# A change to a kernel

A Trainium2 kernel in raw Bass. Each change is traced through the code before it is run; then its result is given, and at the end why.

## The inputs

From the reference program:

~~~python
D_MODEL = 1024
BATCH = 1
SEQ = 1024
DEPTH = 1
CHUNK = 64
D_MLSTM = D_MODEL // 2
D_POOL = D_MODEL - D_MLSTM
N_HEADS = 4
HEAD_DIM = D_MLSTM // N_HEADS
CONV_WIDTH = 4
POOL_WINDOWS = (2, 4, 8, 16)
N_POOL_GROUPS = len(POOL_WINDOWS)
POOL_GROUP_DIM = D_POOL // N_POOL_GROUPS
N_EXPERT_GROUPS = 4
EXPERTS_PER_GROUP = 8
N_EXPERTS = N_EXPERT_GROUPS * EXPERTS_PER_GROUP
TOP_K = 2
D_EXPERT = D_MODEL // 2
MOE_BLOCK = 128
EPS = 1e-6
COL_U = 0
COL_V = COL_U + D_MLSTM
COL_O = COL_V + D_MLSTM
COL_I = COL_O + D_MLSTM
COL_F = COL_I + N_HEADS
COL_P = COL_F + N_HEADS
IN_COLS = COL_P + D_POOL
N_MIXERS = 3
N_HEADS_2 = 16
HEAD_DIM_2 = D_MODEL // N_HEADS_2
Q_BLOCK = 128
SG_CHUNK = 128
SG_WIDTH = D_MODEL
SG_GROUPS = 8
SG_GROUP_DIM = SG_WIDTH // SG_GROUPS
CONV_WIDTH_2 = 31
D_FF = 4 * D_MODEL
N_A = (DEPTH + 2) // N_MIXERS
N_B = (DEPTH + 1) // N_MIXERS
N_C = DEPTH // N_MIXERS
_drawn_inputs = setup_inputs
def setup_inputs(seed=0):
    out = dict(first_inputs(seed))
    for name, value in second_inputs(seed + 1).items():
        if name != "x":
            out[name + "_2"] = value
    return out
def setup_inputs(seed=0):
    import zlib
    import numpy as np
    out = dict(_drawn_inputs(seed))
    spreads = {}
    factors = {'b_igate': 200.0,
     'mlstm_norm_g': 3.845,
     'b_pool': 3.77,
     'b_router_group': 4.393,
     'b_router_expert': 4.141,
     'final_g': 2.733,
     'norm_mix_2': 7.982,
     'fox_q_norm_2': 8.0,
     'fox_k_norm_2': 8.0,
     'norm_mlp_2': 8.0}
    for name, (base, spread) in spreads.items():
        noise = np.random.default_rng([zlib.crc32(name.encode()), seed]).standard_normal(out[name].shape)
        drawn = base * np.exp(spread * noise) if base else spread * noise
        out[name] = jnp.asarray(drawn.astype(out[name].dtype))
    for name, factor in factors.items():
        out[name] = (out[name] * factor).astype(out[name].dtype)
    return out
~~~

## The kernel

This version passes the check below. Parts that the changes do not touch are left out, as marked.

~~~python
from contextlib import ExitStack
import concourse.bass as bass
from concourse import mybir
F32 = mybir.dt.float32
F32R = mybir.dt.float32r
I32 = mybir.dt.int32
U32 = mybir.dt.uint32
BF16 = mybir.dt.bfloat16
ALU = mybir.AluOpType
ACT = mybir.ActivationFunctionType
X = mybir.AxisListType.X
P = 128
S = 1024
D = 1024
TT = S // P
KT = D // P
HALF = 512
EPS = 1e-6
SHIFT_A, SCALE_A, GATE_A, SHIFT_F, SCALE_F, GATE_F = range(6)
NEG = -3.0e38
HM = 4
POOL_PAD = 16
CW = 4
NE = 32
EG = 4
# ... lines 26 to 29 left out
MAXB = S * 2 // P + NE
HF = 16
DH = 64
PAIRS = HF // 2
FF = 4096
FB = FF // HALF
def build(nc, a, out):
    top = ExitStack()
    with top:
        def sbuf(ctx, name, shape, dt=F32):
            return ctx.enter_context(nc.sbuf_tensor(name, shape, dt))
        sems = []
        def phase(f, *more, free=True):
            def sem(name):
                sems.append(nc.alloc_semaphore(name))
                return sems[-1]
# ... lines 46 to 50 left out
        psum = top.enter_context(nc.psum_tensor("psum", [P, 8, HALF], F32))
        bank = [psum[:, i, :] for i in range(8)]
# ... lines 53 to 72 left out
def mixer(nc, a, sbuf, sem, psum, bank, ident, ones, mhalf, mods, x1_dram, moe_dram):
# ... lines 74 to 76 left out
    with ExitStack() as ctx:
# ... lines 78 to 221 left out
                    def square(t):
                        act.wait_ge(s_x[t % 4], 16 * (t // 4 + 1))
                        if t >= 1:
                            act.wait_ge(s_sq, t)
                        act.activation(sq[:], xr[:, t % 4, :], ACT.Square, accum_out=stat[:, t, 0:1]).then_inc(s_sq, 1)
# ... lines 227 to 441 left out
        NC_ = TT
        with ExitStack() as c2:
# ... lines 444 to 469 left out
            with ExitStack() as c3:
                ps2 = sbuf(c3, "pool_sums", [P, 2, POOL_PAD + S])
                fix = sbuf(c3, "pool_fix", [P, HM, 16])
                with nc.Block() as block:
# ... lines 474 to 536 left out
                    def _(act):
# ... lines 538 to 567 left out
                        for g in range(HM):
                            for hf in range(2):
                                act.wait_ge(pm, 2 * g + hf + 1)
                                act.activation(yT[:, HM + g, hf * HALF:(hf + 1) * HALF], bank[2 + hf][:], ACT.Identity,
                                               bias=pcol[:, 28 + g:29 + g]).then_inc(pe_v, 1)
# ... lines 573 to 615 left out
            with ExitStack() as c3:
# ... lines 617 to 631 left out
                steps = [(c, h) for c in range(NC_) for h in range(HM)]
                N = len(steps)
                s_zf, s_zd = sem("r_zeros"), sem("r_zeros_stored")
                with nc.Block() as block:
# ... lines 636 to 672 left out
                    def _(act):
# ... lines 674 to 683 left out
                        for i in range(N):
# ... lines 685 to 687 left out
                            act.activation(hsq[:, i % 2, :], num[:, i % 2, 0:P], ACT.Square, scale=cst[:, i % 2, 1:2],
                                           accum_out=cst[:, i % 2, 2:3]).then_inc(s_sq, 1)
# ... lines 690 to 700 left out
                    def _(dve):
# ... lines 702 to 707 left out
                        def weigh(i):
                            dve.wait_ge(s_de, i + 1)
                            dve.wait_ge(s_qk, i + 1)
                            if i >= 2:
                                dve.wait_ge(s_ni, i - 1)
                            dve.tensor_tensor(st[:, i % 2, :], bank[i % 2][:, 0:P], de[:, i % 2, :], ALU.mult).then_inc(s_st, 1)
                        def normed(i):
                            b = i % 2
                            dve.wait_ge(s_rs, i + 1)
                            dve.scalar_tensor_tensor(cst[:, b, 5:6], cst[:, b, 4:5], float(P) ** 0.5, cst[:, b, 1:2],
                                                     ALU.mult, ALU.mult).then_inc(s_cf, 1)
                            dve.wait_ge(s_cf, i + 1)
                            if i >= 2:
                                dve.wait_ge(s_tr, i - 1)
                            dve.tensor_scalar(hn[:, b, :], num[:, b, 0:P], cst[:, b, 5:6], None, ALU.mult).then_inc(s_hn, 1)
# ... lines 723 to 768 left out
        with ExitStack() as c2:
# ... lines 770 to 781 left out
            s_yh, s_yl, s_wh, s_wl, s_us, w_m, w_t, w_x = [sem("o_" + n) for n in
                ("y_high", "y_low", "w_high", "w_low", "w_used", "mm", "gated", "residual")]
            steps = [(hf, k) for hf in range(2) for k in range(KT)]
# ... lines 785 to 860 left out
def moe(nc, a, sbuf, sem, psum, bank, ident, ones, mhalf, mods, x1_dram, normed_dram, slots_dram, moe_dram, x2_out):
    NG = EG + NE
    with ExitStack() as ctx:
# ... lines 864 to 866 left out
        slots = sbuf(ctx, "slots", [P, MAXB + 1], I32)
        bexp = sbuf(ctx, "block_expert", [1, MAXB], I32)
        npair = sbuf(ctx, "block_pairs", [1, 1], I32)
        logits = sbuf(ctx, "logits", [P, TT, NG])
        stat = sbuf(ctx, "moe_stat", [P, TT, 2])
        WE = KT * DE
# ... lines 873 to 879 left out
        with ExitStack() as c2:
# ... lines 881 to 886 left out
            scale = sbuf(c2, "moe_scale", [P, D])
# ... lines 888 to 892 left out
            with nc.Block() as block:
# ... lines 894 to 925 left out
                def _(dve):
# ... lines 927 to 929 left out
                    def normed(t):
                        dve.wait_ge(s_rs, t + 1)
                        if t >= 2:
                            dve.wait_ge(s_tr, 2 * (t - 1))
                            dve.wait_ge(s_st[t % 2], 16 * (t // 2))
                        dve.scalar_tensor_tensor(xn[:, t % 2, :], x1[:, t, :], stat[:, t, 1:2], gain[:], ALU.mult, ALU.mult).then_inc(s_sc, 1)
                        dve.wait_ge(s_sc, t + 1)
                        dve.tensor_tensor(xn[:, t % 2, :], xn[:, t % 2, :], shift[:], ALU.add).then_inc(s_xn, 1)
# ... lines 938 to 974 left out
        with ExitStack() as c2:
# ... lines 976 to 998 left out
            nb = sbuf(c2, "expert_blocks", [P, NE])
# ... lines 1000 to 1014 left out
            s_c, s_ex, s_m, s_rk, s_ch, s_sl, s_z, s_sc, s_ld = [sem("t_" + n) for n in
# ... lines 1016 to 1141 left out
        with ExitStack() as c2:
            wh = sbuf(c2, "w_high", [P, 2, WE], F32R)
            wl = sbuf(c2, "w_low", [P, 2, WE], F32R)
            xg = sbuf(c2, "gathered", [P, 2, D])
            hTh = sbuf(c2, "block_hT_high", [P, KT, P], F32R)
            hTl = sbuf(c2, "block_hT_low", [P, KT, P], F32R)
# ... lines 1148 to 1155 left out
            s_wh, s_wl, s_us = [sem("b_" + n) for n in ("w_high", "w_low", "w_used")]
# ... lines 1157 to 1160 left out
            HW_ = WE // 2
# ... lines 1162 to 1175 left out
            def split_high(act, kind, n, s, par, halves=(0, 1)):
                act.wait_ge(ld[kind], n * 16 + 16)
                for c in halves:
                    if not isinstance(s, int) or s >= 2:
                        act.wait_ge(s_us, s * 2 + (c - 3))
                    half = slice(c * HW_, (c + 1) * HW_)
                    act.activation(wh[:, par, half], raw[kind][:, half], ACT.Copy).then_inc(s_wh, 1)
            def split_low(dve, kind, s, par, halves=(0, 1)):
                for c in halves:
                    dve.wait_ge(s_wh, s * 2 + (c + 1))
                    half = slice(c * HW_, (c + 1) * HW_)
                    dve.tensor_tensor(wl[:, par, half], raw[kind][:, half], wh[:, par, half].bitcast(F32), ALU.subtract).then_inc(s_wl, 1)
            with nc.Block() as block:
# ... lines 1189 to 1240 left out
                def _(pe):
# ... lines 1242 to 1246 left out
                    def project(b, s, par):
                        w = (wh[:, par].rearrange("p (k n) -> p k n", k=KT), wl[:, par].rearrange("p (k n) -> p k n", k=KT))
                        for k in range(KT):
                            if k % 4 == 0:
                                pe.wait_ge(s_wl, s * 2 + (k // 4 + 1))
                            ins = split_mm(pe, b, (hTh[:, k, :], hTl[:, k, :]), (w[0][:, k, :], w[1][:, k, :]), k == 0, k == KT - 1)
                            if k % 4 == 3:
                                ins.then_inc(s_us, 1)
# ... lines 1255 to 1360 left out
        with ExitStack() as c2:
# ... lines 1362 to 1368 left out
            s_fg, s_a, s_b, s_m, s_y, s_sq, s_e, s_rs, s_o = [sem("e_" + n) for n in ("gain", "first", "second", "gated", "residual", "square", "eps", "rstd", "out")]
            s_g = [[sem(f"e_gather{k}{u}") for u in range(4)] for k in range(2)]
            s_st = [sem("e_store0"), sem("e_store1")]
            with nc.Block() as block:
# ... lines 1373 to 1382 left out
                def _(pool):
                    def root(t):
                        pool.wait_ge(s_sq, t + 1)
                        pool.tensor_scalar(stat[:, t, 0:1], stat[:, t, 0:1], 1.0 / D, EPS, ALU.mult, ALU.add).then_inc(s_e, 1)
                        pool.wait_ge(s_e, t + 1)
                        pool.tensor_tensor(stat[:, t, 1:2], stat[:, t, 0:1], mhalf[:], ALU.pow).then_inc(s_rs, 1)
# ... lines 1389 to 1400 left out
                def _(act):
                    def square(t):
                        act.wait_ge(s_y, t + 1)
                        if t >= 1:
                            act.wait_ge(s_sq, t)
                        act.activation(sq[:], x1[:, t, :], ACT.Square, accum_out=stat[:, t, 0:1]).then_inc(s_sq, 1)
# ... lines 1407 to 1435 left out
def split_mm(pe, out, stationary, moving, start, stop):
    (sh, sl), (mh, ml) = stationary, moving
    pe.matmul(out, sh, mh, start=start, stop=False)
    pe.matmul(out, sh, ml, start=False, stop=False)
    return pe.matmul(out, sl, mh, start=False, stop=stop)
def norm_turn(nc, ctx, tag, sbuf, sem, psum, ident, mhalf, gain_row, mods, scale_at, shift_at, hTh, hTl, src, src_dram, ahead=None):
# ... lines 1442 to 1445 left out
    scale = sbuf(ctx, tag + "_scale", [P, D])
    shift = sbuf(ctx, tag + "_shift", [P, D])
    s_ld = [sem(tag + "_load0"), sem(tag + "_load1")]
    s_sq, s_e, s_rs, s_sc, s_xn, s_tr, s_hi, s_lo, s_rows, s_gain = [sem(tag + "_" + n) for n in
# ... lines 1450 to 1453 left out
    with nc.Block() as block:
# ... lines 1455 to 1468 left out
        def _(act):
            def high(t):
                act.wait_ge(s_tr, t + 1)
                act.activation(hTh[:, :, t * P:(t + 1) * P], turned(t), ACT.Copy).then_inc(s_hi, 1)
            for t in range(TT):
                if src_dram is not None:
# ... lines 1475 to 1477 left out
                act.activation(sq[:], src[:, t % ring, :], ACT.Square, accum_out=stat[:, t, 0:1]).then_inc(s_sq, 1)
# ... lines 1479 to 1483 left out
        def _(pool):
            for t in range(TT):
# ... lines 1486 to 1488 left out
                pool.tensor_tensor(stat[:, t, 1:2], stat[:, t, 0:1], mhalf[:], ALU.pow).then_inc(s_rs, 1)
        @block.vector
        def _(dve):
            def normed(t):
                dve.wait_ge(s_rs, t + 1)
                if t >= 2:
                    dve.wait_ge(s_tr, t - 1)
                dve.scalar_tensor_tensor(xn[:, t % 2, :], src[:, t % ring, :], stat[:, t, 1:2], gain[:], ALU.mult, ALU.mult).then_inc(s_sc, 1)
                dve.wait_ge(s_sc, t + 1)
                dve.tensor_tensor(xn[:, t % 2, :], xn[:, t % 2, :], shift[:], ALU.add).then_inc(s_xn, 1)
            def low(t):
                dve.wait_ge(s_hi, t + 1)
                dve.tensor_tensor(hTl[:, :, t * P:(t + 1) * P], turned(t), hTh[:, :, t * P:(t + 1) * P].bitcast(F32), ALU.subtract).then_inc(s_lo, 1)
            dve.wait_ge(s_rows, 48)
            dve.scalar_tensor_tensor(gain[:], scale[:], 1.0, gain[:], ALU.add, ALU.mult).then_inc(s_gain, 1)
            dve.wait_ge(s_gain, 1)
            normed(0)
            for t in range(TT):
                if t + 1 < TT:
                    normed(t + 1)
                low(t)
        @block.tensor
        def _(pe):
            for t in range(TT):
                pe.wait_ge(s_xn, t + 1)
                if t >= 2:
                    pe.wait_ge(s_lo, t - 1)
# ... lines 1516 to 1518 left out
def attention(nc, a, sbuf, sem, psum, bank, ident, ones, mhalf, mods, x2_dram, f_dram, o_dram):
    w_pk = a["fox_w_in_2"][0].rearrange("(p k) n -> p k n", k=KT)
    with ExitStack() as outer:
        hTh = sbuf(outer, "fox_hT_high", [P, KT, S], F32R)
        hTl = sbuf(outer, "fox_hT_low", [P, KT, S], F32R)
        with ExitStack() as c2:
            xl = sbuf(c2, "fox_x_rows", [P, 2, D])
            norm_turn(nc, c2, "f", sbuf, sem, psum, ident, mhalf, a["norm_mix_2"], mods, 6 + SCALE_A, 6 + SHIFT_A, hTh, hTl, xl, x2_dram)
        with ExitStack() as c2:
# ... lines 1528 to 1532 left out
            s_z, s_wf, s_wh, s_wl, s_f, s_ch, s_st = [sem("v_" + n) for n in ("zeroed", "wforget", "high", "low", "frow", "chain", "stored")]
            with nc.Block() as block:
# ... lines 1535 to 1546 left out
                def _(pe):
                    pe.wait_ge(s_wl, 1)
                    for hf in range(2):
                        at = slice(hf * HALF, (hf + 1) * HALF)
                        for k in range(KT):
                            ins = split_mm(pe, bank[4 + hf], (wfh[:, k, :], wfl[:, k, :]), (hTh[:, k, at], hTl[:, k, at]), k == 0, k == KT - 1)
                        ins.then_inc(s_f, 1)
                @block.scalar
                def _(act):
                    act.wait_ge(s_wf, 32)
                    act.activation(wfh[:], wf[:], ACT.Copy).then_inc(s_wh, 1)
                    act.wait_ge(s_ch, 3)
                    act.activation(fr[:, 1, :], fr[:, 1, :], ACT.Exp, scale=-1.0).then_inc(s_ch, 1)
                    act.wait_ge(s_ch, 4)
                    act.activation(fr[:, 1, :], fr[:, 1, :], ACT.Ln, bias=1.0).then_inc(s_ch, 1)
                @block.vector
                def _(dve):
                    dve.wait_ge(s_wh, 1)
                    dve.tensor_tensor(wfl[:], wf[:], wfh[:].bitcast(F32), ALU.subtract).then_inc(s_wl, 1)
# ... lines 1566 to 1574 left out
        with ExitStack() as c2:
            W3 = 3 * P
            QUADS = TT // 2
            NG = PAIRS * 2 * QUADS
            NT = PAIRS * TT
            NB = NT // 2
            w = sbuf(c2, "w_qkv", [P, KT // 2, W3])
            wh = sbuf(c2, "w_qkv_high", [P, KT, W3], F32R)
            wl = sbuf(c2, "w_qkv_low", [P, KT, W3], F32R)
            qs = sbuf(c2, "q_stacked", [P, 2, 2, S], F32R)
            kh = sbuf(c2, "k_high_twice", [P, 2, 2, S], F32R)
            kl = sbuf(c2, "k_low", [P, 2, 2, S], F32R)
            va = sbuf(c2, "v_high_low", [P, 2, TT, 4 * DH], F32R)
            qk = sbuf(c2, "qk_rows", [P, 4, 2 * P])
# ... lines 1589 to 1596 stand in the diff
            idb = sbuf(c2, "ident_bf16", [P, P], BF16)
            cm = sbuf(c2, "causal_bf16", [P, P], BF16)
# ... lines 1599 to 1634 stand in the diff
                    def weights(m):
                        i, c = divmod(m, 2)
                        if m >= 1:
                            sp.wait_ge(s_wl, m)
                        for g in range(3):
                            sp.dma_start(w[:, :, g * P:(g + 1) * P], w_pk[:, 4 * c:4 * c + 4, g * D + i * P:g * D + (i + 1) * P]).then_inc(s_w, 16)
                    def forget(i, h):
                        if i >= 1:
                            sp.wait_ge(s_add, 16 * (i - 1) + 8 * h + 8)
                        sp.dma_start(F[:, h, :], f_dram[2 * i + h:2 * i + h + 1, :].to_broadcast([P, S])).then_inc(s_f[h], 16)
                    weights(0)
                    for r in range(2):
                        for n, name in enumerate(("fox_q_norm_2", "fox_k_norm_2")):
                            sp.dma_start(gq[rows[r], n:n + 1], a[name][0].rearrange("(d o) -> d o", o=1)).then_inc(s_gain, 16)
# ... lines 1649 to 1653 left out
                    for i in range(PAIRS):
                        if i + 1 < PAIRS:
                            forget(i + 1, 0)
                            forget(i + 1, 1)
                        for m in (2 * i + 5, 2 * i + 6):
                            if m < 2 * PAIRS:
                                weights(m)
                        sp.wait_ge(s_o, 8 * i + 8)
                        sp.dma_start(o_dram[i * P:(i + 1) * P, :], o[:]).then_inc(s_st, 16)
                    sp.wait_ge(s_st, 16 * PAIRS)
                @block.gpsimd
                def _(pool):
                    pool.memset(cf[:], 0.0).then_inc(s_c, 1)
                    pool.memset(mone[:], -1.0).then_inc(s_c, 1)
# ... lines 1668 to 1670 left out
                    pool.affine_select(out=cf[:], in_=cf[:], compare_op=ALU.is_ge, fill=-NEG, base=0,
# ... lines 1672 to 1674 left out
                    def root(m):
                        pool.wait_ge(s_ss, m + 1)
                        pool.tensor_scalar(ss[:, m % 2, :], ss[:, m % 2, :], 1.0 / DH, EPS, ALU.mult, ALU.add).then_inc(s_e, 1)
                        pool.wait_ge(s_e, m + 1)
                        pool.tensor_tensor(ss[:, m % 2, :], ss[:, m % 2, :], mhalf[:].to_broadcast([P, 8]), ALU.pow).then_inc(s_rq, 1)
# ... lines 1680 to 1721 stand in the diff
                        at = slice(t * P, width)
                        for c in range(0, width, HALF):
                            m = min(HALF, width - c)
# ... lines 1725 to 1736 stand in the diff
                            for u in range(2):
                                if s > 2 * g + u:
                                    continue
                                at = (s % 2) * 2 * P + (u * P if s <= 2 * g else 0)
                                ins = pe.transpose(bank[5 + z % 2][:, at:at + P], probs(n, u)[:, s * P:(s + 1) * P], ident[:])
                        ins.then_inc(s_t, 1)
                    def weigh(n, b):
                        i, h, g = where(n)
                        y = y_block[n, b]
# ... lines 1746 to 1752 stand in the diff
                                out_, at = bank[7][:, half:half + 2 * P], slice((s % 2) * 2 * P, (s % 2 + 1) * 2 * P)
                            else:
                                out_, at = bank[7][:, half + P:half + 2 * P], slice(2 * P, 3 * P)
                            pe.matmul(out_, v, pTh[:, y % 2, at], start=s == 0, stop=False)
                            ins = pe.matmul(out_, v, pTl[:, y % 2, at], start=False, stop=s == 2 * g + 1)
# ... lines 1758 to 1791 stand in the diff
                        i, c = divmod(m, 2)
                        act.wait_ge(s_w, 48 * (m + 1))
                        if i >= 1:
                            act.wait_ge(s_pj, 2 * (TT * i - 1) + c + 1)
                        act.activation(wh[:, 4 * c:4 * c + 4, :], w[:], ACT.Copy).then_inc(s_wh, 1)
# ... lines 1797 to 1804 stand in the diff
                        act.wait_ge(s_t, z + 1)
                        if y >= 2:
                            act.wait_ge(s_pv, y - 1)
                        act.activation(pTh[:, y % 2, 0:width], bank[5 + z % 2][:, 0:width], ACT.Copy).then_inc(s_hi, 1)
                    def copy_out(n):
                        i, h, g = where(n)
                        act.wait_ge(s_pv, y_block[n, g] + 1)
                        if g == 0 and h == 0 and i >= 1:
# ... lines 1813 to 1820 stand in the diff
                            act.wait_ge(s_t, z_batch[q // 2 - 2] + 1)
                        act.activation(qk[:, q % 4, :], bank[4][:, 0:2 * P], ACT.Copy).then_inc(s_raw, 1)
                        act.activation(va[:, i % 2, t, :].rearrange("p (a d) -> p a d", d=DH)[:, 0:4:3, :],
                                       bank[4][:, 2 * P:W3].rearrange("p (h d) -> p h d", d=DH), ACT.Copy).then_inc(s_vh, 1)
                    def square(m):
                        act.wait_ge(s_raw, 2 * m + 2)
                        if m >= 1:
                            act.wait_ge(s_ss, m)
                        act.activation(sq[:], qk[:, 2 * (m % 2):2 * (m % 2) + 2, :], ACT.Square).then_inc(s_sq, 1)
                    def high_batch(m):
                        i, c = divmod(m, 4)
                        z = z_batch[m]
                        at = slice(2 * c * P, 2 * (c + 1) * P)
                        src = bank[5 + z % 2]
                        act.wait_ge(s_t, z + 1)
                        for h in range(2):
# ... lines 1837 to 1868 stand in the diff
                    def low_weights(m):
                        c = m % 2
                        dve.wait_ge(s_wh, m + 1)
                        dve.tensor_tensor(wl[:, 4 * c:4 * c + 4, :], w[:], wh[:, 4 * c:4 * c + 4, :].bitcast(F32), ALU.subtract).then_inc(s_wl, 1)
                    def forgotten(j):
                        n, u = divmod(j, 2)
                        i, h, g = where(n)
# ... lines 1876 to 1891 stand in the diff
                        at = slice(2 * g * P, 2 * (g + 1) * P)
# ... lines 1893 to 1900 stand in the diff
                        dve.tensor_tensor(v[:, 1:3, :], bank[4][:, 2 * P:W3].rearrange("p (h d) -> p h d", d=DH), v[:, 0:4:3, :].bitcast(F32), ALU.subtract).then_inc(s_vl, 1)
                    def sums(m):
                        dve.wait_ge(s_sq, m + 1)
                        if m >= 2:
                            dve.wait_ge(s_qn, m - 1)
                        dve.tensor_reduce(ss[:, m % 2, :], sq[:].rearrange("p t (x d) -> p (t x) d", d=DH), X, ALU.add).then_inc(s_ss, 1)
                    def normed(m):
                        dve.wait_ge(s_rq, m + 1)
                        at = qk[:, 2 * (m % 2):2 * (m % 2) + 2, :].rearrange("p t (x d) -> p (t x) d", d=DH)
                        dve.tensor_tensor(at, at, ss[:, m % 2, :].unsqueeze(2).to_broadcast([P, 8, DH]), ALU.mult).then_inc(s_qn, 1)
                    def low_batch(m):
                        i, c = divmod(m, 4)
# ... lines 1913 to 1954 stand in the diff
        ld = {m: sbuf(c2, "fox_out_" + m, [P, 2, S]) for m in ("o", "w")}
        hi = {m: sbuf(c2, "fox_out_" + m + "_high", [P, KT, S], F32R) for m in ("o", "w")}
        lo = {m: sbuf(c2, "fox_out_" + m + "_low", [P, KT, S], F32R) for m in ("o", "w")}
# ... lines 1958 to 1961 left out
        s_x, s_hi, s_lo, s_m, s_g, s_r = [sem("p_" + n) for n in ("x2", "high", "low", "mm", "gated", "residual")]
        with nc.Block() as block:
            @block.sync
            def _(sp):
                for k in range(KT):
                    if k >= 2:
                        sp.wait_ge(s_lo, 2 * (k - 1))
# ... lines 1969 to 1973 left out
            def _(act):
                for k in range(KT):
                    for m in ("o", "w"):
                        act.wait_ge(s_ld[m][k % 2], 16 * (k // 2 + 1))
                        act.activation(hi[m][:, k, :], ld[m][:, k % 2, :], ACT.Copy).then_inc(s_hi, 1)
            @block.tensor
            def _(pe):
                def product(j, b, k):
                    t, hf = divmod(j, 2)
                    rows, at = slice(t * P, (t + 1) * P), slice(hf * HALF, (hf + 1) * HALF)
                    return split_mm(pe, bank[b], (hi["o"][:, k, rows], lo["o"][:, k, rows]), (hi["w"][:, k, at], lo["w"][:, k, at]), k == 0, k == KT - 1)
                for k in range(KT):
                    pe.wait_ge(s_lo, 2 * k + 2)
# ... lines 1987 to 1996 left out
            def _(dve):
                for k in range(KT):
                    for n, m in enumerate(("o", "w")):
                        dve.wait_ge(s_hi, 2 * k + n + 1)
                        dve.tensor_tensor(lo[m][:, k, :], ld[m][:, k % 2, :], hi[m][:, k, :].bitcast(F32), ALU.subtract).then_inc(s_lo, 1)
                dve.wait_ge(s_x, 32)
                for j in range(2 * TT):
                    t, hf = divmod(j, 2)
                    at = slice(hf * HALF, (hf + 1) * HALF)
# ... lines 2006 to 2011 left out
def mlp(nc, a, sbuf, sem, psum, bank, ident, ones, mhalf, mods, x3, hTh, hTl, out):
    W = 2 * P
    NB = FF // W
    NO = 2 * TT
    with ExitStack() as c2:
# ... lines 2017 to 2026 left out
        with ExitStack() as c3:
            norm_turn(nc, c3, "n", sbuf, sem, psum, ident, mhalf, a["norm_mlp_2"], mods, 6 + SCALE_F, 6 + SHIFT_F, hTh, hTl, x3, None, first_weights)
# ... lines 2029 to 2038 left out
        s_h, s_rl, s_sq, s_gh, s_gl, s_o, s_r = [sem("h_" + n) for n in ("hidden", "relu", "squared", "g_high", "g_low", "out", "residual")]
        groups = [(0, 0), (1, 0), (0, 1), (1, 1)]
        def over_blocks(eng, body):
            with eng.Fori(0, NB // 2 - 1) as i:
                for u in range(2):
                    body(i * 2 + u, u, False)
            for u in range(2):
                body(NB - 2 + u, u, u == 1)
        with nc.Block() as block:
            @block.sync
            def _(sp):
# ... lines 2050 to 2059 left out
                for t in range(TT):
                    sp.wait_ge(s_r, (NB - 1) * NO + 2 * t + 2 + 4)
# ... lines 2062 to 2064 left out
            def _(pe):
                pe.sem_inc(s_h, 1)
                pe.sem_inc(s_o, 1)
                def products(n, u, last):
                    pe.wait_ge(s_w1l, n + 2)
                    for g, (m, hf) in enumerate(groups):
# ... lines 2071 to 2162 left out
~~~

## The check

Each version is built for the chip and then run in the instruction-level simulator with its race detector on. The run must end, and the outputs must be finite and agree with the reference within bounds. A version can fail by a data race, a semaphore race, a deadlock, NaN or inf, wrong values, a read of memory that it has not written, or a refusal by the build. The simulator fills memory that was never written with NaN and refuses most reads of bytes that still belong to an earlier tile.

## Change 1, to the kernel above

~~~diff
--- before.py
+++ after.py
@@ -1589,8 +1589,7 @@
             sq = sbuf(c2, "qk_square", [P, 2, 2 * P])
             ss = sbuf(c2, "qk_sums", [P, 2, 8])
             F = sbuf(c2, "forget_sums", [P, 2, S])
-            pe_ = sbuf(c2, "probs_even", [P, 5 * P + 6 * P])
-            po_ = sbuf(c2, "probs_odd", [P, 7 * P + 8 * P])
+            pb = [sbuf(c2, f"probs{g}", [P, (4 * g + 3) * P]) for g in range(4)]
             pTh = sbuf(c2, "probsT_high", [P, 2, HALF], F32R)
             pTl = sbuf(c2, "probsT_low", [P, 2, HALF], F32R)
             o = sbuf(c2, "outT", [P, S])
@@ -1599,36 +1598,56 @@
             cf = sbuf(c2, "causal_float", [P, P])
             gq = sbuf(c2, "qk_gain", [P, 3])
             mone = sbuf(c2, "minus_one", [P, 1])
-            mn = sbuf(c2, "row_min", [P, 4])
-            rs = sbuf(c2, "row_sum", [P, 4])
+            mn = sbuf(c2, "row_min", [P, 8])
+            rs = sbuf(c2, "row_sum", [P, 8])
             rows = (slice(0, DH), slice(DH, P))
             s_gain, s_gn, s_c = sem("a_gain"), sem("a_gain_scaled"), sem("a_consts")
             s_w, s_wh, s_wl = sem("a_w_loaded"), sem("a_w_high"), sem("a_w_low")
             s_pj, s_raw, s_vh, s_vl = sem("a_projected"), sem("a_qk_rows"), sem("a_v_high"), sem("a_v_low")
             s_sq, s_ss, s_e, s_rq, s_qn = sem("a_square"), sem("a_sums"), sem("a_eps"), sem("a_rstd"), sem("a_qk_normed")
             s_lg, s_add, s_ex, s_rc, s_p = sem("a_logits"), sem("a_forgotten"), sem("a_exp"), sem("a_recip"), sem("a_probs")
-            s_t, s_hi, s_lo, s_pv = sem("a_turned"), sem("a_turned_high"), sem("a_turned_low"), sem("a_pv")
+            s_t, s_hi, s_lo, s_pv = sem("a_turned"), sem("a_probs_high"), sem("a_probs_low"), sem("a_pv")
+            s_bh, s_bl = sem("a_batch_high"), sem("a_batch_low")
             s_oc, s_o, s_st = sem("a_out_copied"), sem("a_out_added"), sem("a_out_stored")
             s_f = [sem("a_F0"), sem("a_F1")]
-            slots = range(-TT, NG)
-            z_block, z_batch, y_block = {}, {}, {}
-            for n in slots:
-                for b in range(n % QUADS + 1 if n >= 0 else 0):
-                    y_block[n, b] = len(y_block)
-                    z_block[n, b] = len(z_block) + len(z_batch)
-                if n % 2 == 0 and 0 <= (n + 6) // 2 < NB:
-                    z_batch[(n + 6) // 2] = len(z_block) + len(z_batch)
+            STEPS = 20
+            AHEAD = 4
+            BUSY = 18
+            blocks = [(n, b) for n in range(NG) for b in range(n % QUADS + 1)]
+            NY = len(blocks)
+            y_block = {nb: y for y, nb in enumerate(blocks)}
+            steps = range(-STEPS, NY)
             def where(n):
                 i, r = divmod(n, 2 * QUADS)
                 return i, r // QUADS, r % QUADS
+            def group_at(y):
+                n, b = blocks[y + AHEAD] if 0 <= y + AHEAD < NY else (None, 1)
+                return n if b == 0 else None
+            def left_at(y):
+                n, b = blocks[y - 1] if y >= 1 else (None, None)
+                return n if n is not None and b == n % QUADS else None
+            def products_at(y):
+                i, c = y // STEPS + 1, y % STEPS
+                if i >= PAIRS:
+                    return []
+                return [(TT * i + K // KT, K % KT) for K in range(KT * TT * c // BUSY, min(KT * TT, KT * TT * (c + 1) // BUSY))]
+            def tile_at(y):
+                done = [q for q, k in products_at(y) if k == KT - 1]
+                return done[0] if done else None
+            def batch_at(y):
+                q = tile_at(y) if y >= -STEPS else None
+                return q // 2 if q is not None and q % 2 == 1 else None
+            z_block, z_batch = {}, {}
+            for y in steps:
+                if 0 <= y + 1 < NY:
+                    z_block[blocks[y + 1]] = len(z_block) + len(z_batch)
+                if batch_at(y - 2) is not None:
+                    z_batch[batch_at(y - 2)] = len(z_block) + len(z_batch)
+            holds = {z: ("block", y_block[nb]) for nb, z in z_block.items()} | {z: ("batch", m) for m, z in z_batch.items()}
             def probs(n, u):
                 g = n % QUADS
-                buf = po_ if g % 2 else pe_
-                width = (2 * g + 1 + u) * P
-                start = 0 if u == 0 else (7 * P if g % 2 else 5 * P)
-                return buf[:, start:start + width]
-            def batch_in(n):
-                return (n + 6) // 2 if n % 2 == 0 and 0 <= (n + 6) // 2 < NB else None
+                start = 0 if u == 0 else (2 * g + 1) * P
+                return pb[g][:, start:start + (2 * g + 1 + u) * P]
             with nc.Block() as block:
                 @block.sync
                 def _(sp):
@@ -1680,42 +1699,36 @@
                     def share(j):
                         n, u = divmod(j, 2)
                         pool.wait_ge(s_ex, j + 1)
-                        pool.tensor_tensor(rs[:, j % 4:j % 4 + 1], rs[:, j % 4:j % 4 + 1], mone[:], ALU.pow).then_inc(s_rc, 1)
+                        pool.tensor_tensor(rs[:, j % 8:j % 8 + 1], rs[:, j % 8:j % 8 + 1], mone[:], ALU.pow).then_inc(s_rc, 1)
                         pool.wait_ge(s_rc, j + 1)
-                        pool.tensor_scalar(probs(n, u), probs(n, u), rs[:, j % 4:j % 4 + 1], None, ALU.mult).then_inc(s_p, 1)
-                    for n in slots:
-                        if batch_in(n) is not None:
-                            root(batch_in(n))
-                        if 0 <= n + 1 < NG:
+                        pool.tensor_scalar(probs(n, u), probs(n, u), rs[:, j % 8:j % 8 + 1], None, ALU.mult).then_inc(s_p, 1)
+                    for y in steps:
+                        if batch_at(y - 1) is not None:
+                            root(batch_at(y - 1))
+                        if group_at(y - 1) is not None:
                             for u in range(2):
-                                share(2 * (n + 1) + u)
+                                share(2 * group_at(y - 1) + u)
                 @block.tensor
                 def _(pe):
                     pe.wait_ge(s_c, 6)
-                    def project(n, ks):
-                        q = n + TT
-                        if q >= NT:
-                            return
+                    def project(q, k):
                         i, t = divmod(q, TT)
                         at = slice(t * P, (t + 1) * P)
-                        for k in ks:
-                            if k == 0 and q >= 1:
-                                pe.wait_ge(s_raw, q)
-                                pe.wait_ge(s_vl, q)
-                            if k % 4 == 0:
-                                pe.wait_ge(s_wl, 2 * i + k // 4 + 1)
-                            ins = split_mm(pe, bank[4][:, 0:W3], (hTh[:, k, at], hTl[:, k, at]), (wh[:, k, :], wl[:, k, :]), k == 0, k == KT - 1)
-                            if k % 4 == 3:
-                                ins.then_inc(s_pj, 1)
+                        if k == 0 and q >= 1:
+                            pe.wait_ge(s_raw, q)
+                            pe.wait_ge(s_vl, q)
+                        if k % 4 == 0:
+                            pe.wait_ge(s_wl, 2 * i + k // 4 + 1)
+                        ins = split_mm(pe, bank[4][:, 0:W3], (hTh[:, k, at], hTl[:, k, at]), (wh[:, k, :], wl[:, k, :]), k == 0, k == KT - 1)
+                        if k % 4 == 3:
+                            ins.then_inc(s_pj, 1)
                     def logits(n, u):
-                        if not 0 <= n < NG:
-                            return
                         i, h, g = where(n)
                         t, j = 2 * g + u, 2 * n + u
                         b = 2 * (j % 2)
                         if u == 0:
-                            pe.wait_ge(s_hi, z_batch[4 * i + g] + 1)
-                            pe.wait_ge(s_lo, z_batch[4 * i + g] + 1)
+                            pe.wait_ge(s_bh, 4 * i + g + 1)
+                            pe.wait_ge(s_bl, 4 * i + g + 1)
                         if j >= 2:
                             pe.wait_ge(s_add, j - 1)
                         width = (t + 1) * P
@@ -1725,12 +1738,15 @@
                             pe.matmul(bank[b + c // HALF][:, 0:m], qs[:, i % 2, h, at], kh[:, i % 2, h, c:c + m], start=True, stop=False)
                             pe.matmul(bank[b + c // HALF][:, 0:m], qs[:, i % 2, h, at], kl[:, i % 2, h, c:c + m], start=False, stop=c + m < width)
                         pe.matmul(bank[b + c // HALF][:, m - P:m], idb[:], cm[:], start=False, stop=True).then_inc(s_lg, 1)
+                    def bank_left(z):
+                        if z >= 2:
+                            kind, at = holds[z - 2]
+                            pe.wait_ge(s_hi if kind == "block" else s_bh, at + 1)
+                            pe.wait_ge(s_lo if kind == "block" else s_bl, at + 1)
                     def turn_probs(n, b):
                         i, h, g = where(n)
                         z = z_block[n, b]
-                        if z >= 2:
-                            pe.wait_ge(s_hi, z - 1)
-                            pe.wait_ge(s_lo, z - 1)
+                        bank_left(z)
                         if b == 0:
                             pe.wait_ge(s_p, 2 * n + 2)
                         for s in (2 * b, 2 * b + 1):
@@ -1746,7 +1762,7 @@
                         half = (n % 2) * 2 * P
                         if b == 0 and n >= 2:
                             pe.wait_ge(s_o, n - 1)
-                        pe.wait_ge(s_lo, z_block[n, b] + 1)
+                        pe.wait_ge(s_lo, y + 1)
                         for s in (2 * b, 2 * b + 1):
                             v = va[:, i % 2, s, 2 * DH * h:2 * DH * (h + 1)]
                             if s <= 2 * g:
@@ -1758,34 +1774,24 @@
                         ins.then_inc(s_pv, 1)
                     def turn_batch(m):
                         z = z_batch[m]
-                        if z >= 2:
-                            pe.wait_ge(s_hi, z - 1)
-                            pe.wait_ge(s_lo, z - 1)
+                        bank_left(z)
                         pe.wait_ge(s_qn, m + 1)
                         for x in range(2):
                             for u in range(2):
                                 ins = pe.transpose(bank[5 + z % 2][:, (2 * x + u) * P:(2 * x + u + 1) * P], qk[:, 2 * (m % 2) + u, x * P:(x + 1) * P], ident[:])
                         ins.then_inc(s_t, 1)
-                    for n in slots:
-                        logits(n + 1, 0)
-                        project(n, (0, 1))
-                        logits(n + 1, 1)
-                        project(n, (2, 3))
-                        if n >= 0:
-                            g = n % QUADS
-                            turn_probs(n, 0)
-                            project(n, (4,))
-                            for b in range(g + 1):
-                                if b < g:
-                                    turn_probs(n, b + 1)
-                                    project(n, (5 + b,))
-                                elif g < 3:
-                                    project(n, range(5 + g, KT))
-                                weigh(n, b)
-                        else:
-                            project(n, range(4, KT))
-                        if batch_in(n) is not None:
-                            turn_batch(batch_in(n))
+                    for y in steps:
+                        if 0 <= y + 1 < NY:
+                            turn_probs(*blocks[y + 1])
+                        if group_at(y) is not None:
+                            logits(group_at(y), 0)
+                            logits(group_at(y), 1)
+                        for q, k in products_at(y):
+                            project(q, k)
+                        if y >= 0:
+                            weigh(*blocks[y])
+                        if batch_at(y - 2) is not None:
+                            turn_batch(batch_at(y - 2))
                 @block.scalar
                 def _(act):
                     def high_weights(m):
@@ -1797,8 +1803,8 @@
                     def exp(j):
                         n, u = divmod(j, 2)
                         act.wait_ge(s_add, j + 1)
-                        act.activation(probs(n, u), probs(n, u), ACT.Exp, scale=-1.0, bias=mn[:, j % 4:j % 4 + 1],
-                                       accum_out=rs[:, j % 4:j % 4 + 1]).then_inc(s_ex, 1)
+                        act.activation(probs(n, u), probs(n, u), ACT.Exp, scale=-1.0, bias=mn[:, j % 8:j % 8 + 1],
+                                       accum_out=rs[:, j % 8:j % 8 + 1]).then_inc(s_ex, 1)
                     def high_probs(n, b):
                         z, y = z_block[n, b], y_block[n, b]
                         width = HALF if b < n % QUADS else 3 * P
@@ -1813,8 +1819,7 @@
                             act.wait_ge(s_st, 16 * i)
                         half = (n % 2) * 2 * P
                         act.activation(o[rows[h], 2 * g * P:2 * (g + 1) * P], bank[7][rows[1 - h], half:half + 2 * P], ACT.Copy).then_inc(s_oc, 1)
-                    def rows_out(n):
-                        q = n + TT
+                    def rows_out(q):
                         i, t = divmod(q, TT)
                         act.wait_ge(s_pj, 2 * q + 2)
                         if q >= 4:
@@ -1837,32 +1842,27 @@
                             act.activation(qs[rows[h], i % 2, h, at], src[rows[h], 0:2 * P], ACT.Copy, scale=gq[rows[h], 2:3])
                             act.activation(kh[rows[h], i % 2, h, at], src[rows[h], 2 * P:HALF], ACT.Copy, scale=gq[rows[h], 1:2])
                             ins = act.activation(kh[rows[1 - h], i % 2, h, at], src[rows[h], 2 * P:HALF], ACT.Copy, scale=gq[rows[h], 1:2])
-                        ins.then_inc(s_hi, 1)
+                        ins.then_inc(s_bh, 1)
                     high_weights(0)
                     high_weights(1)
                     act.wait_ge(s_gn, 1)
-                    for n in slots:
-                        if batch_in(n - 1) is not None:
-                            high_batch(batch_in(n - 1))
-                        if n >= 1:
-                            copy_out(n - 1)
-                        if 0 <= n + 1 < NG:
-                            exp(2 * n + 2)
-                        if n >= 0:
-                            high_probs(n, 0)
-                        if n % TT == TT - 1 and n // TT + 2 < PAIRS:
-                            high_weights(2 * (n // TT + 2))
-                        if 0 <= n + 1 < NG:
-                            exp(2 * n + 3)
-                        if n >= 0:
-                            for b in range(1, n % QUADS + 1):
-                                high_probs(n, b)
-                        if n + TT < NT:
-                            rows_out(n)
-                            if n % 2 == 1:
-                                square((n + 7) // 2)
-                        if n % TT == TT - 1 and n // TT + 2 < PAIRS:
-                            high_weights(2 * (n // TT + 2) + 1)
+                    for y in steps:
+                        if 0 <= y + 1 < NY:
+                            high_probs(*blocks[y + 1])
+                        if group_at(y - 1) is not None:
+                            exp(2 * group_at(y - 1))
+                            exp(2 * group_at(y - 1) + 1)
+                        if batch_at(y - 3) is not None:
+                            high_batch(batch_at(y - 3))
+                        if left_at(y) is not None:
+                            copy_out(left_at(y))
+                        if y % STEPS == BUSY and y // STEPS + 2 < PAIRS:
+                            high_weights(2 * (y // STEPS + 2))
+                            high_weights(2 * (y // STEPS + 2) + 1)
+                        if tile_at(y) is not None:
+                            rows_out(tile_at(y))
+                        if batch_at(y) is not None:
+                            square(batch_at(y))
                     copy_out(NG - 1)
                 @block.vector
                 def _(dve):
@@ -1876,16 +1876,16 @@
                         width = (2 * g + u + 1) * P
                         if u == 0 and g == 0:
                             dve.wait_ge(s_f[h], 16 * (i + 1))
-                        if n >= 2 and u == 0:
-                            dve.wait_ge(s_t, z_block[n - 2, (n - 2) % QUADS] + 1)
+                        if n >= QUADS and u == 0:
+                            dve.wait_ge(s_t, z_block[n - QUADS, g] + 1)
                         dve.wait_ge(s_lg, j + 1)
                         b = 2 * (j % 2)
                         dve.tensor_tensor_reduce(probs(n, u), psum[:, b:b + 2, :].rearrange("p b n -> p (b n)")[:, 0:width], F[:, h, 0:width],
-                                                 1.0, -NEG, ALU.add, ALU.min, mn[:, j % 4:j % 4 + 1]).then_inc(s_add, 1)
+                                                 1.0, -NEG, ALU.add, ALU.min, mn[:, j % 8:j % 8 + 1]).then_inc(s_add, 1)
                     def low_probs(n, b):
                         z, y = z_block[n, b], y_block[n, b]
                         width = HALF if b < n % QUADS else 3 * P
-                        dve.wait_ge(s_hi, z + 1)
+                        dve.wait_ge(s_hi, y + 1)
                         dve.tensor_tensor(pTl[:, y % 2, 0:width], bank[5 + z % 2][:, 0:width], pTh[:, y % 2, 0:width].bitcast(F32), ALU.subtract).then_inc(s_lo, 1)
                     def add_out(n):
                         i, h, g = where(n)
@@ -1893,8 +1893,7 @@
                         half = (n % 2) * 2 * P
                         dve.wait_ge(s_oc, n + 1)
                         dve.tensor_tensor(o[rows[h], at], o[rows[h], at], bank[7][rows[h], half:half + 2 * P], ALU.add).then_inc(s_o, 1)
-                    def v_low(n):
-                        q = n + TT
+                    def v_low(q):
                         i, t = divmod(q, TT)
                         dve.wait_ge(s_vh, q + 1)
                         v = va[:, i % 2, t, :].rearrange("p (a d) -> p a d", d=DH)
@@ -1913,42 +1912,37 @@
                         z = z_batch[m]
                         at = slice(2 * c * P, 2 * (c + 1) * P)
                         src = bank[5 + z % 2]
-                        dve.wait_ge(s_hi, z + 1)
+                        dve.wait_ge(s_bh, m + 1)
                         for h in range(2):
                             dve.scalar_tensor_tensor(qs[rows[1 - h], i % 2, h, at], src[rows[h], 0:2 * P], gq[rows[h], 2:3],
                                                      qs[rows[h], i % 2, h, at].bitcast(F32), ALU.mult, ALU.subtract)
                             ins = dve.scalar_tensor_tensor(kl[rows[h], i % 2, h, at], src[rows[h], 2 * P:HALF], gq[rows[h], 1:2],
                                                            kh[rows[h], i % 2, h, at].bitcast(F32), ALU.mult, ALU.subtract)
-                        ins.then_inc(s_lo, 1)
+                        ins.then_inc(s_bl, 1)
                     dve.wait_ge(s_gain, 64)
                     dve.tensor_scalar(gq[:, 2:3], gq[:, 0:1], -DH ** -0.5, None, ALU.mult).then_inc(s_gn, 1)
                     dve.wait_ge(s_gn, 1)
                     low_weights(0)
                     low_weights(1)
-                    for n in slots:
-                        if 0 <= n + 1 < NG:
-                            forgotten(2 * n + 2)
-                        if batch_in(n - 1) is not None:
-                            low_batch(batch_in(n - 1))
-                        if n >= 1:
-                            add_out(n - 1)
-                        if batch_in(n) is not None:
-                            sums(batch_in(n))
-                        if n >= 0:
-                            low_probs(n, 0)
-                        if n % TT == TT - 1 and n // TT + 2 < PAIRS:
-                            low_weights(2 * (n // TT + 2))
-                        if 0 <= n + 1 < NG:
-                            forgotten(2 * n + 3)
-                        if batch_in(n) is not None:
-                            normed(batch_in(n))
-                        if n >= 0:
-                            for b in range(1, n % QUADS + 1):
-                                low_probs(n, b)
-                        if n + TT < NT:
-                            v_low(n)
-                        if n % TT == TT - 1 and n // TT + 2 < PAIRS:
-                            low_weights(2 * (n // TT + 2) + 1)
+                    for y in steps:
+                        if 0 <= y + 1 < NY:
+                            low_probs(*blocks[y + 1])
+                        if batch_at(y - 2) is not None:
+                            normed(batch_at(y - 2))
+                        if group_at(y) is not None:
+                            forgotten(2 * group_at(y))
+                            forgotten(2 * group_at(y) + 1)
+                        if batch_at(y - 1) is not None:
+                            sums(batch_at(y - 1))
+                        if batch_at(y - 3) is not None:
+                            low_batch(batch_at(y - 3))
+                        if left_at(y) is not None:
+                            add_out(left_at(y))
+                        if y % STEPS == BUSY and y // STEPS + 2 < PAIRS:
+                            low_weights(2 * (y // STEPS + 2))
+                            low_weights(2 * (y // STEPS + 2) + 1)
+                        if tile_at(y) is not None:
+                            v_low(tile_at(y))
                     add_out(NG - 1)
 def fox_out(nc, a, sbuf, sem, psum, bank, ident, ones, mhalf, mods, x2_dram, o_dram, x3):
     with ExitStack() as c2:
~~~

### Trace

1. Hunks in order.
- `pe_`/`po_` become four tiles `pb[g]` of (4g+3)P floats.
- `mn`, `rs` grow from 4 to 8 columns.
- `s_bh`, `s_bl` are new. `s_hi`/`s_lo` now count probability blocks only.
- Slot tables become `blocks`, `steps`, `group_at`, `left_at`, `products_at`, `tile_at`, `batch_at`, `z_block`, `z_batch`, `holds`.
- Pool: `share` uses j % 8 and the loop runs over y.
- PE: `project(q, k)`, `logits` waits, `bank_left`, the `weigh` wait, the loop.
- ACT: `exp` columns, `rows_out(q)`, `s_bh`, the loop.
- DVE: the `forgotten` reuse wait, `low_probs`, `v_low(q)`, `s_bl`, the loop.

2. Space. `hTh`+`hTl` 65536; `w` 6144; `wh`+`wl` 24576; `qs`, `kh`, `kl` 49152; `va` 16384; `qk` 4096; `sq` 2048; `ss` 64; `F` 8192; `pb` 36·128·4 = 18432; `pTh`+`pTl` 8192; `o` 4096; `idb`, `cm`, `cf` 1024; `gq` 12; `mone` 4; `mn`+`rs` 64. The sum is 208016 bytes. About 208 KiB, 212992 bytes, is usable by the Trainium skill's SBUF page, so 4976 remain. The outer `ident` needs 512; `mhalf` acts as one column. `ones` and the rest of the outer allocations are left out. The margin is thin but nothing printed fills it.

3. Static tables. Groups have 1, 2, 3, 4 blocks per head, so 20 per pair; NY = 160 and y runs −20..159. `products_at` gives K from 64c//18 up to 64(c+1)//18: c=0 has 0..2, c=2 has 7..10, c=17 ends at 63, c=18 and 19 are empty. K = 7, 15, ..., 63 fall at c = 2, 4, 6, 8, 11, 13, 15, 17, never two per step, so `done[0]` loses nothing. Batches fall at c = 4, 8, 13, 17. Index 0 is guarded by `is not None`, and negative list indices by `0 <= y + AHEAD`.

4. Do the z numbers match PE order? The table gives each y first block y+1, then `batch_at(y - 2)`. PE issues `turn_probs(*blocks[y + 1])` first and `turn_batch` last in the same y. Thus the `s_t` value z+1 names the right transpose on every reader.

5. Banks 5 and 6. `bank_left(z)` looks up `holds[z - 2]` and waits on either `s_hi`/`s_lo` at y+1 or `s_bh`/`s_bl` at m+1. Blocks increment in y order and batches in m order on one engine each, so each count has one meaning. For block y+1 with y ≥ 0, z−2 may be block y (when a batch came between), block y−1, or a batch turned in PE step y−2; for block 0 it is batch 1, turned in PE step −10. All are read by ACT and DVE in step y−1 at the latest: `high_probs(*blocks[y + 1])` handles block y there, and `batch_at(y - 3)` handles that batch. DVE reads after `s_hi` or `s_bh`, so ACT and DVE do not read the bank together.

6. Are logits ahead of their batch? Turns are at c = 6, 10, 15, 19 and copies one step later. Group g of pair i has logits at y = 20i−4, 20i−3, 20i−1, 20i+2. Its batches are copied at 20i−13, 20i−9, 20i−4 and 20i. The waits `s_bh` and `s_bl` at 4i+g+1 fit, and each is issued in an earlier step.

7. Reuse of `pb[g]` and the 8 columns. `forgotten(2n)` waits `s_t` for `z_block[n - QUADS, g]`, the last transposition of the group that last held `pb[g]`. That transpose followed `s_p` at 2(n−4)+2, so `exp` and `share` of j−8 and j−7 are over; `mn` and `rs` columns j%8 are free too. Widths: u=0 takes (2g+1)P, u=1 takes (2g+2)P, total (4g+3)P, exactly the tile. Group n starts at block y+4 and group n−4 ends by block y−3, turned in PE step y−4, so the wait is on the past.

8. Could projection block itself in a step that closes one tile and opens another? At c=2 PE runs K=7, then q=1, k=0 waits `s_raw` 1 and `s_vl` 1. ACT reaches `rows_out(0)` after `high_probs` (turn already issued), `exp` of y−1, an older batch, and `copy_out` of block y−1. DVE reaches `v_low` after `forgotten(group_at(y))`, whose logits precede the products on PE. Neither needs PE past K=7. The suspected circle is open.

9. Remaining step waits. `weigh(y)` needs `s_lo` y+1, from DVE step y−1. `s_o` n−1 needs group n−2, left by step y−1 even where group n−1 has one block. `turn_batch` needs `s_qn`: square at y0, sums and root at y0+1, normed and turn at y0+2. Logits at y need `share` in Pool step y+1; the turn for that group is in PE step y+3. `qk` rows: `rows_out(4)` at c=11 waits batch 0, turned at c=6; q=10 at next c=6 waits batch 3, turned at the previous c=19.

10. Weights, both halves now back to back at c=18. ACT `high_weights(m+1)` needs SP `weights(m+1)`, which waits `s_wl` m+1 from `low_weights(m)`. DVE reaches that without needing ACT beyond `high_weights(m)`. SP in trip a issues `forget(a+1, 0)` near y=20a+2 and `forget(a+1, 1)` near 20a+12, then waits for `low_weights(2a+4)` at 20a+18. `F` for the next pair is first wanted at 20a+16, after those forgets are issued. For the first pair, lines 1649 to 1653 are left out; head 0 is still wanted before `low_weights(2)`, as it was in the old DVE order, and head 1 only at y=6. The old weights are released by `s_pj` 2(8i−1)+c+1, met at c=17.

11. Double buffers across pairs. `va` of pair i is first overwritten at 20(i−1)+2, after `s_pj` of a product that follows the last weigh of pair i−2 on PE; TensorE matmuls complete in program order by the Trainium skill's TensorE page. `qs`, `kh`, `kl` writes follow `s_t` after the old logits likewise. The `va` reads are covered by `s_vl` 8i+8 before `weigh(20i)`. Pair 7 has no following project: `weigh(149)` waits `s_lo` 150, whose instruction is behind `v_low(63)` on DVE's queue, strict FIFO by the same page, and `v_low` waited `s_vh`.

12. Bank 7: `weigh` of group n can write one half while ACT or DVE reads the other half of group n−1; the Trainium skill's PSUM page calls same-bank overlap a collision. The wait that permits it, `s_o` n−1, is unchanged, so old `copy_out(n-1)` had the same unordered overlap with `weigh(n, 0)`. The exposure persists but is not created here. A new group's start clears bits only after the former group's sum is complete.

13. The tail: `left_at(159)` covers block 158, and the final `copy_out(NG - 1)` and `add_out(NG - 1)` cover block 159. SP's last store waits `s_o` 64, which is reached.

14. Weighing: no circle and no uncovered overwrite turned up. The riskiest new access is `forgotten` writing `pb[g]` four groups on, closed by `dve.wait_ge(s_t, z_block[n - QUADS, g] + 1)`. Residual doubt lies in the SBUF margin and bank 7. The forecast is a pass.

Verdict before the run: it passes the check (chance of passing: 83 in 100).

### Result

The version failed with a data race.

~~~text
PsumBankConflict: PSUM bank conflict (core 0): Activation READ(psum) and the earlier PE WRITE(psum) both use PSUM bank 7, partitions 64-95, and nothing orders them: the earlier instruction is PE instruction #5138 and engine Activation is only synchronized with PE instructions through #5122.
Prior Instruction I-8716 :  PE Matmult out=[dt.float32@psum_set+3840:[[4096, 128], [1, 256]]] in=[dt.float32r@probsT_low_set+768:[[1024, 128], [1, 256]], dt.float32r@v_high_low_set+256:[[4096, 128], [1, 128]]] start_tensor_calc=False stop_tensor_calc=False tile_size=(128, 128) tile_position=(0, 0)  update:S[a_pv]++1
Current Instruction I-13084 : ACT Activation wait:S[a_pv]>=1 out=[dt.float32@outT_set:[[1024, 64], [1, 256]]] in=[dt.float32@psum_set+265728:[[4096, 64], [1, 256]], 0, 1, 0] func=ActivationFunctionType.Copy  update:S[a_out_copied]++1
~~~

## Trying a fix

Bank 7 is index 3584 onward. The earlier PE write at 3840 is the second half, `weigh(1, 0)`. The current Activation waits `a_pv` 1, so it is `copy_out(0)`. Step 12 saw this overlap but wrongly called it old. Before, ACT and DVE issued `copy_out(n-1)` and `add_out(n-1)` ahead of `high_probs(n, 0)` and `low_probs(n, 0)`, so the `s_lo` wait of `weigh(n, 0)` covered both reads. Now `high_probs(*blocks[y + 1])` and its `low_probs` run in step y-1, while `left_at(y)` copies and adds in step y. The `s_o` wait asks only for n-1, which covers group n-2. A repair can keep a group's first product behind `add_out(n-1)`. Waiting for `s_o` n supplies that for both readers, and keeps the new block order.

~~~diff
--- before.py
+++ after.py
@@ -1761,6 +1761,6 @@
                         y = y_block[n, b]
                         half = (n % 2) * 2 * P
-                        if b == 0 and n >= 2:
-                            pe.wait_ge(s_o, n - 1)
+                        if b == 0 and n >= 1:
+                            pe.wait_ge(s_o, n)
                         pe.wait_ge(s_lo, y + 1)
                         for s in (2 * b, 2 * b + 1):
~~~

`add_out(n-1)` follows `s_oc`, so `s_o` n orders both reads of bank 7 before the next group's writes. The new risk is a circle: in step y, ACT and DVE first need the transposition of block y+1, the logits of `group_at(y)` and older batches, all issued by PE before `weigh(y)`. The store behind `s_st` needs only work of earlier steps. No space is added. A second fault hidden behind the first remains the main doubt. Chance of passing: 88 in 100.

The patched version passed the check.

The run confirms that waiting for `s_o` n orders the bank 7 accesses without a deadlock in the simulator; it names no separate DVE conflict, and the patched version was not run on a chip. In the try, the call written `high_probs(*blocks[y + 1])` has to be read with the step's own y: step y-1 handles block y and step y handles block y+1. The patch cures the fault and keeps the new block order. It gives up the overlap of a group's first weighing with the previous group's copy and add.

## Why change 1 failed

The rule comes from the Trainium skill's PSUM page: two engines that access one bank and quadrant at the same time collide even at disjoint columns, so separate halves do not remove the need for an order. Before the change, DVE's queue order behind the `s_lo` wait supplied the order. By that page an overlap on a chip raises `PSUM_COLLISION` and mostly gives the reader wrong data.

The trace in hindsight. Step 12 went wrong. It found the right bank, engines and rule, then stated that "old `copy_out(n-1)` had the same unordered overlap with `weigh(n, 0)`". It checked only that the `s_o` wait was unchanged.

The removed line `pe.wait_ge(s_lo, z_block[n, b] + 1)` has to be read with the removed DVE loop, where `add_out(n - 1)` stands before `low_probs(n, 0)`. Writing out y = 0 and y = 1 for ACT, DVE and PE in the new loops would have shown that the count no longer carries that order.

Step 14 then left bank 7 as "residual doubt" instead of ranking it first. Three slips do not change the outcome. In step 3, c = 2 has K = 7..9, not 7..10. Step 11 argues from `weigh(149)`, but pair 7 begins with `weigh(140)`, which waits for `s_lo` 141, already behind `v_low(63)` of step 137. In step 13, `left_at(159)` is `None`, because block 158 is not the last of group 63; group 62 is left at `left_at(156)`, and the final `copy_out(NG - 1)` and `add_out(NG - 1)` cover group 63, so `s_o` still reaches 64.

To carry over. When a change reorders one engine's loop, check which waits relied on a semaphore implying that earlier instructions in that queue had finished; two engines that use different halves of one PSUM bank still have to be ordered where they touch the same 32-partition quadrant.
